# A change to a kernel

A Trainium2 kernel in raw Bass. Each change is traced through the code before it is run; then its result is given, and at the end why.

## The inputs

From the reference program:

~~~python
D_MODEL = 1024
BATCH = 1
SEQ = 256
DEPTH = 2
N_META = 16
N_HEADS = 16
N_KV_HEADS = 4
HEAD_DIM = 64
GROUP = N_HEADS // N_KV_HEADS
WINDOW = 128
BLOCK = 128
ATTN_SCALE = 1.0 / math.sqrt(HEAD_DIM)
Q_DIM = N_HEADS * HEAD_DIM
KV_DIM = N_KV_HEADS * HEAD_DIM
QKV_DIM = Q_DIM + 2 * KV_DIM
NEG_INF = -1e30
NUM_BUCKETS = 32
MAX_EXACT = NUM_BUCKETS // 2
MAX_DISTANCE = 128
RWKV_HEAD = 64
RWKV_HEADS = D_MODEL // RWKV_HEAD
D_DECAY_LORA = 64
D_AAA_LORA = 64
D_GATE_LORA = 160
GN_EPS = 64e-5
D_FF = int(round(8 * D_MODEL / 3 / 256)) * 256
N_EXPERTS = 8
TOP_K = 2
D_FF_EXPERT = 7 * D_MODEL // 2
ALPHA = (2 * DEPTH) ** 0.25
BETA = (8 * DEPTH) ** -0.25
LN_EPS = 1e-5
N_ATTN = (DEPTH + 1) // 2
N_RWKV = DEPTH // 2
kernel_name = "hybrid_swa_sink_rwkv7_moe_deepnorm"
~~~

The reference program's inputs, by name, type and shape:

~~~text
x: float32 [1, 256, 1024]
meta_tokens: float32 [16, 1024]
rel_bias: float32 [32, 16]
ln_mix_g: float32 [2, 1024]
ln_mix_b: float32 [2, 1024]
ln_ffn_g: float32 [2, 1024]
ln_ffn_b: float32 [2, 1024]
attn_w_qkv: float32 [1, 1024, 1536]
attn_b_qkv: float32 [1, 1536]
attn_sinks: float32 [1, 16]
attn_w_o: float32 [1, 1024, 1024]
rwkv_mu: float32 [1, 6, 1024]
rwkv_w0: float32 [1, 1024]
rwkv_w1: float32 [1, 1024, 64]
rwkv_w2: float32 [1, 64, 1024]
rwkv_a0: float32 [1, 1024]
rwkv_a1: float32 [1, 1024, 64]
rwkv_a2: float32 [1, 64, 1024]
rwkv_g1: float32 [1, 1024, 160]
rwkv_g2: float32 [1, 160, 1024]
rwkv_k_k: float32 [1, 1024]
rwkv_k_a: float32 [1, 1024]
rwkv_r_k: float32 [1, 16, 64]
rwkv_w_rkv: float32 [1, 3, 1024, 1024]
rwkv_lnx_g: float32 [1, 1024]
rwkv_lnx_b: float32 [1, 1024]
rwkv_w_o: float32 [1, 1024, 1024]
ffn_w_gu: float32 [1, 1024, 5632]
ffn_w_down: float32 [1, 2816, 1024]
moe_router: float32 [1, 1024, 8]
moe_w_gu: float32 [1, 8, 1024, 7168]
moe_w_down: float32 [1, 8, 3584, 1024]
~~~

## The kernel

This version passes the check below. Parts that the changes do not touch are left out, as marked.

~~~python
from contextlib import ExitStack
import numpy as np
import concourse.bass as bass
from concourse import mybir
from concourse.alu_op_type import AluOpType as ALU
F32, I32 = mybir.dt.float32, mybir.dt.int32
F32R = mybir.dt.float32r
ACT = mybir.ActivationFunctionType
AX = mybir.AxisListType
P = 128
D = 1024
KC = D // P
N_META, SEQ = 16, 256
T = N_META + SEQ
HEADS, KV_HEADS, HD = 16, 4, 64
WINDOW = 128
D_FF, D_FFE, EXPERTS = 2816, 3584, 8
FT, FTE = D_FF // P, D_FFE // P
ALPHA = 4 ** 0.25
LN_EPS, GN_EPS = 1e-5, 64e-5
# ... lines 21 to 34 left out
KN_ALL = 515
# ... lines 36 to 42 left out
CH = 64
N_CH = 1 + SEQ // CH
START = [0] + [N_META + CH * i for i in range(SEQ // CH)]
TEXT = slice(N_META, T)
# ... lines 47 to 101 left out
GROUP = 512
# ... lines 103 to 115 left out
CAP = 96
TOKENS = T - N_META
TT = TOKENS // P
PASSES = -(-TOKENS // CAP)
HALF = EXPERTS // 2 * CAP
JOBS = 2 * KC
# ... lines 122 to 124 left out
def gn_scaled(k):
    return GN_ROOT + (1 if k == 0 else 2 * k)
# ... lines 127 to 132 stand in the diff
NORM_BANK = [4, 4, 0, 4]
BIG_SLOTS_AT, BIG_PUT, BIG_SCATTER = 0, 1, 1
BLK = 32
BLOCKS = CAP // BLK
MASKS = ["low2", "low2T", "upper_eq", "upper"] + [f"off{b}" for b in LEVELS] + ["eye64"]
def build(nc, A, OUT):
    ctx = ExitStack()
    with ctx:
        def sb(name, shape, dtype=F32):
            return ctx.enter_context(nc.sbuf_tensor(name, shape, dtype))
        def sem(name):
            return ctx.enter_context(nc.semaphore(name))
        ring = sb("ring", [P, SLOTS, TILES * P])
        h = sb("h", [P, KC, T])
        with nc.sbuf_tensor("z", [P, KC, T], F32) as z, nc.sbuf_tensor("sq", [P, KC, T], F32) as sq:
            pass
        z_r, sq_r = sb("z_rounded", [P, KC, T], F32R), sb("sq_rounded", [P, KC, T], F32R)
        rstd = sb("rstd", [P, T])
        eye = sb("eye", [P, P])
        ones_d = sb("ones_d", [P, P])
# ... lines 153 to 157 left out
        with nc.sbuf_tensor("arena", [P, ARENA], F32) as arena, nc.sbuf_tensor("spare", [P, SPARE], F32) as spare:
# ... lines 159 to 164 left out
        PS = ctx.enter_context(nc.psum_tensor("PS", [P, 8, 512], F32))
        scratch = nc.dram_tensor("bias_lines", (HEADS, 2 * LINE), F32, kind="Internal").ap()
        def carve(start, *shape, memory=arena):
            n = int(np.prod(shape))
            assert start + n <= memory.shape[1], (start, shape)
            v = memory[:, start:start + n]
            if len(shape) == 1:
                return v
            names = "abcde"[:len(shape)]
            return v.rearrange(f"p ({' '.join(names)}) -> p {' '.join(names)}", **dict(zip(names, shape)))
# ... lines 175 to 192 left out
        bias = carve(4196, HEADS * KN_ALL)
# ... lines 194 to 262 left out
        put = sb("put", [P, EXPERTS, TOKENS], F32R)
# ... lines 264 to 276 left out
        before = next_of(EXPERTS, EXPERTS)
# ... lines 278 to 281 left out
        place = next_of(TT, EXPERTS)
        slot_gate = next_of(EXPERTS)
        most = next_of(1)
        places = next_of(PASSES * CAP + P)
        numbers = places[:, 0:PASSES * CAP]
        tri = places[:, PASSES * CAP:PASSES * CAP + P]
        BIG_AT = ARENA - IN_ARENA * BIG
        assert WORK_AT + taken[0] <= BIG_AT and IN_ROWS * BIG <= 2 * TT * D
# ... lines 290 to 292 left out
        BIG_FREE = [[n for n in range(SL_MOE - SLOTS, SL_MOE)
                     if BIG * i < TILES * P * (n % SLOTS + 1) and TILES * P * (n % SLOTS) < BIG * (i + 1)]
# ... lines 295 to 300 stand in the diff
        hi_free, slab_used = sem("rounded_weights_used"), sem("slab_multiplied")
        first_part, first_hi = [sem(f"first_slab_part{i}") for i in range(3)], sem("first_slab_quarters_rounded")
# ... lines 303 to 313 left out
        hn_ps, hn_hi_set, hn_split = sem("tokens_T_in_psum"), sem("tokens_T_rounded"), sem("tokens_T_split")
        x_ps, x_kept_a, x_kept_v = sem("gathered_in_psum"), sem("gathered_kept_by_scalar"), sem("gathered_kept_by_vector")
# ... lines 316 to 325 left out
        s_bias = [sem(f"bias{t}_loaded") for t in range(len(Q_TILES))]
# ... lines 327 to 334 left out
        zsum = [sem(f"residual{i}_added") for i in range(4)]
        z_front = [sem(f"residual{i}_six_tiles_summed") for i in range(3)]
        ln_pe = [sem(f"ln{i}_sums") for i in range(4)]
        ln_dve = [sem(f"ln{i}_vector_steps") for i in range(4)]
        ln_act = [sem(f"ln{i}_scalar_steps") for i in range(4)]
# ... lines 340 to 352 left out
        picked = sem("picks_built")
        yn_rounded, yn_split = sem("expert_out_rounded"), sem("expert_out_split")
# ... lines 355 to 362 stand in the diff
        block = ctx.enter_context(nc.Block())
        @block.sync
        def _(sp):
            sp.dma_start(rbias[0:33, :], A["rel_bias"]).then_inc(s_attn, 16)
            sp.dma_start(onehot[0:33, :], A["onehot"]).then_inc(s_attn, 16)
            sp.dma_start(h[:, 0:4, :], A["h0"][:, 0:4, :]).then_inc(s_h0, 16)
            sp.dma_start(h[:, 4:KC, :], A["h0"][:, 4:KC, :]).then_inc(s_h0_rest, 16)
            for i in range(4):
                sp.dma_start(quarter(ring[:, 0, :], i), quarter(A["slabs"][0, :, :], i))\
                  .then_inc(loaded[0] if i == 3 else first_part[i], 16)
            for j in range(1, SLOTS):
                if j == SL_WO:
                    for s in s_bias:
                        sp.wait_ge(s, 32)
                sp.dma_start(ring[:, j, :], A["slabs"][j, :, :]).then_inc(loaded[j], 16)
            def more_slabs(first, last, used):
                whole = -(-first // SLOTS), last // SLOTS
                for n in range(first, SLOTS * whole[0]):
                    sp.wait_ge(used, n - SLOTS + 1)
                    sp.dma_start(ring[:, n % SLOTS, :], A["slabs"][n, :, :]).then_inc(loaded[n % SLOTS], 16)
                with sp.Fori(*whole) as i:
                    for j in range(SLOTS):
                        sp.wait_ge(used, SLOTS * i + (j - SLOTS + 1))
# ... lines 386 to 388 left out
                for n in range(SLOTS * whole[1], last):
                    sp.wait_ge(used, n - SLOTS + 1)
                    sp.dma_start(ring[:, n % SLOTS, :], A["slabs"][n, :, :]).then_inc(loaded[n % SLOTS], 16)
# ... lines 392 to 395 left out
            for j in range(len(IN_RING)):
                sp.wait_ge(slab_taken, max(BIG_FREE[j]) + 1)
                load_big(j, j)
            sp.wait_ge(slab_used, SL_MOE)
            for j in range(len(IN_RING), BIG_SLOTS - IN_ROWS):
                load_big(j, j)
            sp.wait_ge(x_ps, JOBS)
            for j in range(BIG_SLOTS - IN_ROWS, BIG_SLOTS):
                load_big(j, j)
            with sp.Fori(1, N_BIG // BIG_SLOTS) as i:
                for j in range(BIG_SLOTS):
                    sp.wait_ge(big_used, BIG_SLOTS * i + (j - BIG_SLOTS + 1))
                    load_big(j, BIG_SLOTS * i + j)
            sp.wait_ge(rt_dve, RT_FLAG)
            with sp.If(sp.value_load(flag[0:1, 0:1]) > 0):
                with sp.Fori(0, PASSES - 1) as i:
                    for j in range(BIG_SLOTS):
                        sp.wait_ge(big_used, N_BIG * i + (N_BIG + j - BIG_SLOTS + 1))
                        if j == BIG_SLOTS - IN_ROWS:
                            sp.wait_ge(x_ps, JOBS * i + 2 * JOBS)
                        load_big(j, j)
                    with sp.Fori(1, N_BIG // BIG_SLOTS) as c:
# ... lines 418 to 427 stand in the diff
            pool.dma_start(sinks[:, :], A["sinks"].broadcast_to([P, HEADS])).then_inc(s_sinks, 16)
            pool.dma_start(vec[:, :], A["vecs"]).then_inc(s_early, 16)
            pool.dma_start(eye[:, :], A["squares"][:, 0:P]).then_inc(s_early, 16)
# ... lines 431 to 436 left out
            for t, (q0, qn, kn) in enumerate(Q_TILES):
                at = 1
                for s, k0, k1 in KEYS[t]:
                    src = bass.AP(tensor=scratch.tensor, offset=s * LINE + T - q0 - qn + k0,
                                  ap=[[1, qn], [2 * LINE, HEADS], [1, k1 - k0]])
                    pool.dma_start(bias_of(t)[0:qn, :, at:at + k1 - k0], src).then_inc(s_bias[t], 16)
                    at = at + k1 - k0
# ... lines 444 to 447 left out
            pool.dma_start(ones_d[:, :], A["squares"][:, P:2 * P]).then_inc(s_const, 16)
            pool.dma_start(same_head[:, :], A["squares"][:, 2 * P:3 * P]).then_inc(s_const, 16)
            pool.dma_start(mean_head[:, :], A["squares"][:, 3 * P:4 * P]).then_inc(s_const, 16)
            pool.dma_start(masks[:, :, :], A["masks"]).then_inc(s_const, 16)
            pool.dma_start(to_head[:, :, :], A["to_head"]).then_inc(s_const, 16)
            pool.dma_start(from_head[:, :, :], A["from_head"]).then_inc(s_const, 16)
# ... lines 454 to 467 left out
            def sum_front(l):
                cols = columns_of(l)
                pool.wait_ge(zsum[l], 2)
                pool.tensor_tensor(out=sq[:, KC - 1, cols], in0=z[:, 0, cols], in1=z[:, 1, cols], op=ALU.add)\
                    .then_inc(z_front[l], 1)
                for m in range(2, FRONT):
                    pool.wait_ge(zsum[l], m + 1)
# ... lines 475 to 479 left out
            pool.dma_start(lora1[:, :, :], A["lora1"]).then_inc(s_lora1, 16)
            pool.dma_start(w2a2, A["lora2"][:, 0, :]).then_inc(s_lora2, 16)
            pool.dma_start(g2[:, :, :], A["lora2"][:, 1:3, :]).then_inc(s_lora2, 16)
# ... lines 483 to 487 left out
            for part, c, *level in order:
# ... lines 489 to 492 left out
                if part == "first":
                    for g in range(2):
                        at = (slice(None), slice(4 * g, 4 * g + 4), slice(0, n))
# ... lines 496 to 498 left out
                    for g in range(2):
                        at = (slice(None), slice(4 * g, 4 * g + 4), slice(0, n))
# ... lines 501 to 503 left out
                elif part == "level":
                    for g in range(2):
                        at = (slice(None), slice(4 * g, 4 * g + 4), slice(0, n))
                        if len(levels_done) >= 2:
                            pool.wait_ge(c_pe, PT[("u", *levels_done[-2], g)])
                        pool.tensor_tensor(out=otm[len(levels_done) % 2][at], in0=ltm[q][at],
                                           in1=mask(f"off{LEVELS[level[0]]}"), op=ALU.mult).then_inc(c_pool, 1)
                    levels_done.append((c, level[0]))
                elif part == "x" and c:
                    at = (slice(None), slice(None), slice(START[c], START[c] + n))
                    pool.tensor_tensor(out=z[at], in0=r_[at], in1=k_[at], op=ALU.mult).then_inc(rk_steps, 1)
                    pool.wait_ge(rk_steps, c)
                    pool.tensor_tensor(out=z[at], in0=z[at], in1=v_all("r_k", n), op=ALU.mult).then_inc(rk_set, 1)
            for m in range(KC):
                pool.wait_ge(gn_dve, GN_NORMED + m)
                pool.tensor_tensor(out=gated_y[:, m, TEXT], in0=r_[:, m, TEXT], in1=g_[:, m, TEXT], op=ALU.mult)\
                    .then_inc(gn_pool, 1)
            sum_front(2)
            pool.wait_ge(slab_used, SL_MOE)
            pool.dma_start(router[:, :, :], A["router"]).then_inc(s_router, 16)
# ... lines 524 to 529 stand in the diff
                def mm(out, w, x, start, stop):
                    return pe.matmul(out, x, w, start=start, stop=stop) if tokens_stay else \
# ... lines 532 to 563 left out
            def layer_norm(l):
                cols = columns_of(l)
                n = (cols.stop - cols.start) // 4
                if l < 3:
                    pe.wait_ge(z_front[l], FRONT - 1)
                    mm = pe.matmul(PS[:, 0, cols], ones_d[:, :], sq[:, KC - 1, cols], start=True, stop=False)
                    if l == 0:
                        mm.then_inc(gu_free, 2)
                    for k in range(FRONT, KC):
                        pe.wait_ge(zsum[l], k + 1)
                        mm = pe.matmul(PS[:, 0, cols], ones_d[:, :], z[:, k, cols], start=False, stop=k == KC - 1)
                    mm.then_inc(ln_pe[l], 1)
                for k in range(KC):
                    pe.wait_ge(ln_act[l], k + 1)
                    for j in range(4):
                        mm = pe.matmul(PS[32 * j:32 * j + 32, 1, 0:n], ones_d[:, 0:32], by_group(sq[:, k, cols])[:, j, :],
                                       start=k == 0, stop=k == KC - 1)
                mm.then_inc(ln_pe[l], 1)
                if l < 3:
                    keep_clock(10, 7)
                pe.wait_ge(ln_dve[l], KC + 2)
                for j in range(4):
                    mm = pe.matmul(PS[:, NORM_BANK[l] + j, 0:n], ones_d[32 * j:32 * j + 1, :], rstd[32 * j:32 * j + 1, 0:n],
                                   start=True, stop=True)
                mm.then_inc(ln_pe[l], 1)
                if l == 1:
                    keep_clock(12, 3)
# ... lines 591 to 642 left out
            def transposes(u):
# ... lines 644 to 648 left out
                for p in range(2):
                    for i, (_, n) in enumerate(parts):
                        at = qn * (len(parts) * p + i)
# ... lines 652 to 752 left out
            for i, (name, m) in enumerate(ITEMS):
                at = slice(P * m, P * (m + 1))
# ... lines 755 to 828 left out
            def per_head(g, b, n_out, width, *pairs, col=0):
                for m in range(4 * g, 4 * g + 4):
                    at = col + CH * (m - 4 * g)
# ... lines 832 to 867 left out
            for part, c, *level in order:
                n, q = tokens_of(c), c % 2
                last = len(levels_of(c)) - 1
                if part == "first":
                    A, B, K, V = (rows_of(x, c) for x in (kk, a_, k_, v_))
# ... lines 873 to 958 left out
            for k in range(KC):
                pe.wait_ge(ln_act[2], LN_READY + k)
# ... lines 961 to 979 left out
            def gather(o):
                def rows_of(j, rows, first):
                    half, k = divmod(j, KC)
                    for t in range(TT):
                        mm = pe.matmul(PS[:, X_BANK[j % 8], 0:HALF], rows[:, t, P * k:P * k + P],
                                       pick[:, t, 4 * half:4 * half + 4, :].rearrange("p e c -> p (e c)"),
                                       start=first and t == 0, stop=not first and t == TT - 1)
                    return mm
                pe.wait_ge(hn_hi_set, TT * o + TT)
# ... lines 989 to 991 left out
                pe.wait_ge(hn_split, TT * o + TT)
                for j in range(2):
                    rows_of(j, hn_lo, False).then_inc(x_ps, 1)
# ... lines 995 to 1000 stand in the diff
                        pe.wait_ge(x_kept_v if j % 2 else x_kept_a, KC * o + (j // 2 - 3))
                    rows_of(j, hn_hi, True)
                    rows_of(j, hn_lo, False).then_inc(x_ps, 1)
            def gates_of_slots(o):
                pe.wait_ge(rt_dve, RT_GATES)
                for e in range(EXPERTS):
                    for t in range(TT):
                        mm = pe.matmul(PS[0:CAP, 4, 2 * EXPERTS * e:2 * EXPERTS * (e + 1)], pick[:, t, e, :],
                                       gates_hl[:, t, :, :].rearrange("p i e -> p (i e)"), start=t == 0, stop=t == TT - 1)
                mm.then_inc(slots_ps, 1)
            def slots_to_tokens(o):
                pe.wait_ge(slots_kept, o + 1)
                for e in range(EXPERTS):
                    for t in range(TT):
                        mm = pe.transpose(PS[0:CAP, 4 + e // 2, TOKENS * (e % 2) + P * t:TOKENS * (e % 2) + P * (t + 1)],
                                          pick[:, t, e, :].bitcast(F32), eye[:, :])
                mm.then_inc(put_ps, 1)
# ... lines 1018 to 1033 stand in the diff
                        for j, piece in w:
                            mm = pe.matmul(out(j, b), x(b), piece, start=first(b), stop=last, skip_group_check=True)
                    return mm
                def quad(j):
                    return slice(BLK * j, BLK * (j + 1))
                def gate_or_up(i, w):
# ... lines 1040 to 1046 stand in the diff
                        pe.wait_ge(gate_used, GROUPS * q + 1)
                    if i % PH == 0 and phase == 3:
                        pe.wait_ge(rows_set, GROUPS * q + 1)
                    for c in range(2):
                        k = 2 * (i % PH) + c
                        mm = pieces(lambda j, b: PS[quad(j), bank + b, 0:PIECE],
                                    lambda b: x_all[:, k, CAP * e + BLK * b:CAP * e + BLK * (b + 1)],
                                    [(j, w[:, PIECE * (QUADS * c + j):PIECE * (QUADS * c + j + 1)]) for j in range(QUADS)],
                                    lambda b: k == 0, k == KC - 1)
# ... lines 1056 to 1062 stand in the diff
                        tiles.setdefault(t, []).append((j, w[:, OUT_PIECE * x:OUT_PIECE * (x + 1)]))
                    for t, parts in tiles.items():
# ... lines 1065 to 1086 left out
            gather(0)
            for e in range(EXPERTS):
# ... lines 1089 to 1107 stand in the diff
                act.wait_ge(loaded[n % SLOTS], 16 * (n // SLOTS + 1))
                if n >= 2:
                    act.wait_ge(hi_free, n - 1)
                    act.wait_ge(slab_taken, n - 1)
                act.activation(w_hi[:, n % 2, :], ring[:, n % SLOTS, :], ACT.Copy).then_inc(hi_set, 1)
            def round_quarter(n, i):
# ... lines 1114 to 1117 left out
                act.activation(quarter(w_hi[:, n % 2, :], i), quarter(ring[:, n % SLOTS, :], i), ACT.Copy)\
                   .then_inc(hi_set if i == 3 else part_hi, 1)
            def layer_norm(l):
                cols = columns_of(l)
                for k in range(KC):
                    act.wait_ge(ln_dve[l], k + 1)
                    act.activation(sq[:, k, cols], z[:, k, cols], ACT.Square).then_inc(ln_act[l], 1)
                act.wait_ge(ln_dve[l], 9)
                n = (cols.stop - cols.start) // 4
                act.activation(rstd[:, 0:n], rstd[:, 0:n], ACT.Sqrt).then_inc(ln_act[l], 1)
                if l == 0:
                    for k in range(KC):
                        act.wait_ge(ln_dve[l], 11 + k)
                        act.activation(h_hi[:, k, :], z[:, k, :], ACT.Identity, bias=v_of(f"b{l}", k))\
                           .then_inc(h_hi_set, 1)
                for k in range(KC):
                    act.wait_ge(ln_dve[l], 11 + k)
                    act.activation(h[:, k, cols], z[:, k, cols], ACT.Identity, bias=v_of(f"b{l}", k))\
                       .then_inc(ln_act[l], 1)
            act.wait_ge(s_h0, 16)
            for k in range(KC):
                if k == 4:
                    act.wait_ge(s_h0_rest, 16)
                act.activation(sq_r[:, k, :], h[:, k, :], ACT.Copy).then_inc(h_hi_set, 1)
# ... lines 1142 to 1149 left out
            for j in range(2):
                act.activation(kx[:, j, 1:T + 1], PS[:, j, 0:T], ACT.Identity, bias=v_of("b_k", j)).then_inc(qkv_kept, 1)
            act.wait_ge(qkv_kept, 2)
            act.wait_ge(s_ones, 2)
            act.activation(kx_last[:, :, 0:17], kx[:, :, 0:17], ACT.Copy).then_inc(qkv_kept, 1)
            act.activation(kx_last[:, :, 17:KN_MAX], kx[:, :, 65:T + 1], ACT.Copy).then_inc(qkv_kept, 1)
# ... lines 1156 to 1166 left out
            def exps(u):
                q0, qn, kn = Q_TILES[UNITS[u][0]]
                act.wait_ge(sc_dve, 2 * (u + 1))
                for p in range(2):
                    a = act.activation(pr[0:qn, u % 4, p, 0:kn + 1], pr[0:qn, u % 4, p, 0:kn + 1], ACT.Exp, scale=-1.0,
                                       bias=mn[0:qn, u % 4, p:p + 1], accum_out=den[0:qn, u % 4, p:p + 1])
# ... lines 1173 to 1233 left out
            for i, (name, m) in enumerate(ITEMS):
# ... lines 1235 to 1237 left out
                out, bias = (cum, "w0") if name == "w" else (a_, "a0")
# ... lines 1239 to 1274 left out
            for part, c, *level in order:
                n, q = tokens_of(c), c % 2
                i = level[0] if level else 0
                at = {"x": 4, "sa": 6, "y": 4, "level": 0, "first": 2}.get(part)
# ... lines 1279 to 1284 left out
                for g in range(2):
# ... lines 1286 to 1296 left out
                    act.activation(out, rows, ACT.Copy).then_inc(c_act, 1)
# ... lines 1298 to 1303 left out
            for m in range(KC):
                act.wait_ge(gn_dve, GN_NORMED + m)
                act.activation(sq[:, m, TEXT], r_[:, m, TEXT], ACT.Square).then_inc(gn_act, 1)
            act.wait_ge(gn_dve, GN_SUM)
            act.activation(rstd[:, 0:CH], rstd[:, 0:CH], ACT.Sqrt).then_inc(gn_act, 1)
            round_slab(SL_O2 + 1)
            for k in range(KC):
                act.wait_ge(gn_dve, gn_out(k))
                act.activation(out_hi[:, k, TEXT], r_[:, k, TEXT], ACT.Copy).then_inc(out_hi_set, 1)
# ... lines 1313 to 1315 left out
            def round_rows(o):
                for t in range(TT):
                    act.wait_ge(hn_ps, TT * o + (t + 1))
                    act.activation(hn_hi[:, t, :].rearrange("p (b c) -> p b c", b=2), PS[:, 2 * t:2 * t + 2, :],
                                   ACT.Copy).then_inc(hn_hi_set, 1)
            def keep_gathered(o):
                for j in range(0, JOBS, 2):
                    half, k = divmod(j, KC)
                    act.wait_ge(x_ps, JOBS * o + (j + 1))
                    act.activation(x_all[:, k, HALF * half:HALF * (half + 1)], PS[:, X_BANK[j % 8], 0:HALF],
                                   ACT.Copy).then_inc(x_kept_a, 1)
            def expert(o, q, e):
                if e:
                    round_out(q - 1, e - 1)
                else:
                    act.wait_ge(put_ps, o + 1)
                    for c in range(2):
                        act.activation(put[0:CAP, 4 * c:4 * c + 4, :].rearrange("p (b e) t -> p b (e t)", b=2),
                                       PS[0:CAP, 4 + 2 * c:6 + 2 * c, :], ACT.Copy).then_inc(put_kept, 1)
# ... lines 1335 to 1339 left out
            def round_out(q, e):
                act.wait_ge(big_used, BIG_EXPERT * q + BIG_EXPERT)
                for j in (0, 2):
                    for b in range(BLOCKS):
                        a = act.activation(*moved(j, b), ACT.Copy)
                    a.then_inc(y_moved_a, 1)
                gate = slot_gate[0:CAP, e:e + 1]
                for i in range(2):
                    at = slice(GROUP * i, GROUP * (i + 1))
# ... lines 1349 to 1363 stand in the diff
                with act.Fori(1, PASSES) as i:
                    round_rows(i)
# ... lines 1366 to 1373 stand in the diff
                def __init__(self, s, n=0):
                    self.s, self.n = s, n
                def step(self, ins):
                    self.n = self.n + 1
                    ins.then_inc(self.s, 1)
                    dve.wait_ge(self.s, self.n)
                def mark(self, ins):
                    self.n = self.n + 1
                    ins.then_inc(self.s, 1)
            tt = lambda o, a, b, op=ALU.mult: dve.tensor_tensor(out=o, in0=a, in1=b, op=op)
# ... lines 1384 to 1389 left out
            def left(lo, x, hi, wait, value, done):
                dve.wait_ge(wait, value)
                tt(lo, x, hi.bitcast(F32), ALU.subtract).then_inc(done, 1)
            def residual(l, base, chunks, cols=slice(0, T), first_bank=0):
                slabs = KC * chunks // TILES
                for n in range(slabs):
                    dve.wait_ge(slab_used, base + n + 1)
                    for m in range(KC):
                        if (chunks * (m + 1) - 1) // TILES == n:
                            dve.scalar_tensor_tensor(out=z[:, m, cols], in0=h[:, m, cols], scalar=ALPHA,
                                                     in1=PS[:, (m + first_bank) % 8, cols],
                                                     op0=ALU.mult, op1=ALU.add).then_inc(zsum[l], 1)
                    if base + n + 2 < SL_MOE and n < slabs - 1:
                        split_slab(base + n + 2)
            def layer_norm(l):
                s = Steps(ln_dve[l])
                dve.wait_ge(ln_pe[l], 1)
                dve.wait_ge(zsum[l], 8 if l < 3 else 4 * EXPERTS + 1)
                cols = columns_of(l)
                for k in range(KC):
                    s.mark(dve.tensor_tensor(out=z[:, k, cols], in0=z[:, k, cols], in1=PS[:, 0, cols], op=ALU.subtract))
                dve.wait_ge(ln_pe[l], 2)
                n, bank = (cols.stop - cols.start) // 4, NORM_BANK[l]
                s.mark(dve.tensor_scalar(rstd[:, 0:n], PS[:, 1, 0:n], LN_EPS, 1.0 / D ** 2, ALU.add, ALU.mult))
                dve.wait_ge(ln_act[l], 9)
                s.step(dve.reciprocal(rstd[:, 0:n], rstd[:, 0:n]))
                dve.wait_ge(ln_pe[l], 3)
                for k in range(KC):
                    s.mark(dve.scalar_tensor_tensor(out=by_group(z[:, k, cols]), in0=by_group(z[:, k, cols]),
                                                    scalar=v_of(f"g{l}", k), in1=PS[:, bank:bank + 4, 0:n],
                                                    op0=ALU.mult, op1=ALU.mult))
                    if l == 0 and k:
                        split_normed(k - 1)
                if l == 0:
                    split_normed(KC - 1)
                    split_slab(SL_GU + 1)
            def split_normed(k):
                dve.wait_ge(h_hi_set, KC + k + 1)
                dve.wait_ge(ln_dve[0], 11 + k)
                dve.scalar_tensor_tensor(out=h_lo[:, k, :], in0=z[:, k, :], scalar=v_of("b0", k),
                                         in1=h_hi[:, k, :].bitcast(F32), op0=ALU.add, op1=ALU.subtract).then_inc(h_split, 1)
# ... lines 1431 to 1622 left out
            def step(ins):
                ins.then_inc(c_dve, 1)
                steps.append(ins)
# ... lines 1626 to 1631 left out
            for part, c, *level in order:
# ... lines 1633 to 1646 left out
                if part == "first":
                    at = MASKS.index("upper_eq")
# ... lines 1649 to 1691 left out
            def scale(k):
# ... lines 1693 to 1734 left out
            def split_rows(o, t):
                dve.wait_ge(hn_hi_set, TT * o + (t + 1))
                two_banks = lambda x: x.rearrange("p (b c) -> p b c", b=2)
                tt(two_banks(hn_lo[:, t, :]), PS[:, 2 * t:2 * t + 2, :], two_banks(hn_hi[:, t, :]).bitcast(F32),
                   ALU.subtract).then_inc(hn_split, 1)
            def build_picks(first, half):
                four = [P, TT, EXPERTS // 2, CAP]
                at = slice(4 * half, 4 * half + 4)
                tt(pick[:, :, at, :], first.unsqueeze(1).unsqueeze(1).broadcast_to(four),
                   place[:, :, at].unsqueeze(3).broadcast_to(four), ALU.is_equal).then_inc(picked, 1)
            def keep_gathered(o):
                for j in range(1, JOBS, 2):
                    half, k = divmod(j, KC)
                    dve.wait_ge(x_ps, JOBS * o + (j + 1))
# ... lines 1749 to 1770 left out
            def keep_slot_gates(o):
                dve.wait_ge(slots_ps, o + 1)
                at = 2 * EXPERTS + 1
                dve.tensor_copy(slot_gate[0:CAP, :], PS[0:CAP, 4, 0:at * EXPERTS - EXPERTS:at]).then_inc(pads, 1)
                dve.wait_ge(pads, o + 1)
                tt(slot_gate[0:CAP, :], slot_gate[0:CAP, :], PS[0:CAP, 4, EXPERTS:at * EXPERTS:at], ALU.add)\
                    .then_inc(slots_kept, 1)
            def split_out(q, e):
# ... lines 1779 to 1783 left out
                for i in range(2):
                    at = slice(GROUP * i, GROUP * (i + 1))
                    dve.wait_ge(yn_rounded, 2 * q + (i + 1))
                    dve.scalar_tensor_tensor(out=yn_lo[0:CAP, at], in0=y_rows[0:CAP, at], scalar=slot_gate[0:CAP, e:e + 1],
                                             in1=yn_hi[0:CAP, at].bitcast(F32), op0=ALU.mult, op1=ALU.subtract)\
# ... lines 1789 to 1798 stand in the diff
                    add_out(q - 1, 0)
                    add_out(q - 1, 1)
                else:
                    keep_slot_gates(o)
                for g in range(GROUPS):
                    dve.wait_ge(gated, GROUPS * q + (g + 1))
                    tt(hid, hid, PS[:, 0:BLOCKS, 0:PIECE]).then_inc(gate_used, 1)
                    dve.wait_ge(gate_used, GROUPS * q + (g + 1))
                    dve.wait_ge(big_used, BIG_EXPERT * q + 2 * PH * (g + 1))
                    tt(hid, hid, PS[:, 3:3 + BLOCKS, 0:PIECE]).then_inc(rows_set, 1)
                    dve.wait_ge(rows_set, GROUPS * q + (g + 1))
# ... lines 1810 to 1816 stand in the diff
            add_out(EXPERTS - 1, 0)
            add_out(EXPERTS - 1, 1)
            with dve.If(dve.value_load(flag[0:1, 0:1]) > 0):
                with dve.Fori(1, PASSES) as i:
                    split_rows(i, 0)
                    split_rows(i, 1)
                    build_picks(numbers[:, bass.ds(CAP * i, CAP)], 0)
                    build_picks(numbers[:, bass.ds(CAP * i, CAP)], 1)
                    keep_gathered(i)
                    for e in range(EXPERTS):
                        expert(i, EXPERTS * i + e, e)
# ... lines 1828 to 1836 stand in the diff
def tiles_of(w):
    k, m = w.shape
    return w.reshape(k // P, P, m // P, P).transpose(2, 0, 1, 3).reshape(-1, P, P)
def gate_up_tiles(w):
    k, f = w.shape
    t = w.reshape(k // P, P, 2, f // 2 // P, P).transpose(3, 2, 0, 1, 4)
    return t.reshape(-1, P, P)
def chunked(v):
    return v.reshape(-1, P).T
def t5_buckets():
    n = np.arange(T)
    f = np.maximum(n, 1).astype(np.float32)
    large = 16 + (np.log(f / np.float32(16)) / np.float32(np.log(8.0)) * np.float32(16)).astype(np.int32)
# ... lines 1850 to 1868 left out
    before = np.broadcast_to((np.arange(8)[None, :] < np.arange(8)[:, None]).astype(np.float32), (P, 8, 8))
# ... lines 1870 to 1883 left out
def layout(x, meta_tokens, rel_bias, ln_mix_g, ln_mix_b, ln_ffn_g, ln_ffn_b, attn_w_qkv, attn_b_qkv, attn_sinks,
# ... lines 1885 to 1904 left out
    lora1 = np.concatenate([rwkv_w1[0], rwkv_a1[0], rwkv_g1[0]], 1).reshape(KC, P, 288).transpose(1, 0, 2)
    lora2 = np.zeros((P, 3, D), np.float32)
    lora2[0:64, 0], lora2[64:, 0] = rwkv_w2[0], rwkv_a2[0]
    lora2[:, 1], lora2[:, 2] = rwkv_g2[0][0:P], np.tile(rwkv_g2[0][P:], (4, 1))
    h0 = np.concatenate([meta_tokens, x[0]], 0)
    return {
        "h0": h0.T.reshape(KC, P, T).transpose(1, 0, 2),
        "slabs": np.concatenate(parts, 0),
        "moe": np.concatenate(moe, 0),
        "vecs": np.concatenate([chunked(v) for v in vecs], 1),
        "rel_bias": np.concatenate([rel_bias[:, order], np.full((1, HEADS), NEG, np.float32)], 0),
        "b_v": bqkv[None, D + 256:],
# ... lines 1917 to 1922 stand in the diff
    import concourse.bacc as bacc
    from concourse.bass_utils import run_bass_kernel_spmd
    nc = bacc.Bacc("TRN2", target_bir_lowering=False, num_devices=1)
# ... lines 1926 to 1932 stand in the diff
~~~

## The check

Each version is built for the chip and then run in the instruction-level simulator with its race detector on. The run must end, and the outputs must be finite and agree with the reference within bounds. A version can fail by a data race, a semaphore race, a deadlock, NaN or inf, wrong values, a read of memory that it has not written, or a refusal by the build. The simulator fills memory that was never written with NaN and refuses most reads of bytes that still belong to an earlier tile.

## Change 1, to the kernel above

~~~diff
--- before.py
+++ after.py
@@ -127,6 +127,7 @@
 def gn_out(k):
     return GN_ROOT + (2 * k + 3 if k < KC - 1 else 2 * KC)
 LN_READY = 10
+LAST_SCALED = 10
 FRONT = 6
 ARENA = 28800
 SPARE = 2496
@@ -295,6 +296,12 @@
                     for i in IN_RING]
         sq_flat = sq_r[:, :, :].rearrange("p k t -> p (k t)")
         pick = sq_flat[:, 0:TT * EXPERTS * CAP].rearrange("p (t e c) -> p t e c", t=TT, e=EXPERTS)
+        z_rows = z[:, :, :].rearrange("p k t -> p (k t)")[:, 0:TT * D].rearrange("p (t d) -> p t d", t=TT)
+        gb = h[:, :, :].rearrange("p k t -> p (k t)")[:, 0:2 * D].rearrange("p (i d) -> p i d", i=2)
+        stats, mean_var = rstd[:, 0:24].rearrange("p (t c) -> p t c", t=TT), rstd[:, 24:28].rearrange("p (t c) -> p t c", t=TT)
+        off_mean, warm = rstd[:, 28:30], rstd[:, 30:31]
+        def last_part(c):
+            return c % TT, slice(GROUP * (c // TT), GROUP * (c // TT + 1))
         yn_hi, yn_lo = sq_flat[:, 0:D], sq_flat[:, D:2 * D]
         loaded = [sem(f"slab_loaded{j}") for j in range(SLOTS)]
         hi_set, slab_taken = sem("slab_rounded"), sem("slab_split")
@@ -355,8 +362,11 @@
         y_moved_a, y_moved_v = sem("out_rows_moved_by_scalar"), sem("out_rows_moved_by_vector")
         slots_ps, slots_kept = sem("slot_gates_in_psum"), sem("slot_gates_kept")
         put_ps, put_kept = sem("puts_in_psum"), sem("puts_kept")
-        summed_again = sem("last_norm_summed_again")
         s_out = sem("out_stored")
+        z_rows_set = sem("scaled_rows_of_tokens_set")
+        s_last_norm = sem("last_norm_rows_loaded")
+        last_dve, last_act = sem("last_norm_vector_steps"), sem("last_norm_scalar_steps")
+        last_pool, last_out_set = sem("last_norm_gpsimd_parts"), sem("last_norm_vector_parts")
         def moved(j, b):
             return (y_rows[BLK * b:BLK * (b + 1), OUT_PIECE * j:OUT_PIECE * (j + 1)],
                     PS[BLK * j:BLK * (j + 1), 6 + b // 2, OUT_PIECE * (b % 2):OUT_PIECE * (b % 2 + 1)])
@@ -418,10 +428,15 @@
                         for j in range(BIG_SLOTS):
                             sp.wait_ge(big_used, N_BIG * i + BIG_SLOTS * c + (N_BIG + j - BIG_SLOTS + 1))
                             load_big(j, BIG_SLOTS * c + j)
-            for k in range(0, KC, 2):
-                sp.wait_ge(ln_act[3], LN_READY + k + 1)
-                sp.dma_start(OUT[:, k:k + 2, :], h[:, k:k + 2, N_META:T]).then_inc(s_out, 16)
-            sp.wait_ge(s_out, 16 * KC // 2)
+            sp.dma_start(gb[:, :, :], A["last_norm"].unsqueeze(0).broadcast_to([P, 2, D])).then_inc(s_last_norm, 16)
+            for c in range(4):
+                t, at = last_part(c)
+                if c % 2:
+                    sp.wait_ge(last_out_set, c // 2 + 1)
+                else:
+                    sp.wait_ge(last_pool, c // 2 + 1)
+                sp.dma_start(OUT[:, t, at], z_rows[:, t, at]).then_inc(s_out, 16)
+            sp.wait_ge(s_out, 16 * 4)
         @block.gpsimd
         def _(pool):
             pool.dma_start(bv[0:1, :], A["b_v"]).then_inc(s_bv, 16)
@@ -524,6 +539,12 @@
             pool.dma_start(before[:, :, :], A["before"]).then_inc(s_router, 16)
             pool.dma_start(places, A["places"][:, 0:PASSES * CAP + P]).then_inc(s_router, 16)
             pool.dma_start(ones[:, :], A["places"][:, PASSES * CAP + P:]).then_inc(s_router, 16)
+            pool.wait_ge(s_last_norm, 16)
+            for c in (0, 2):
+                t, at = last_part(c)
+                pool.wait_ge(last_dve, LAST_SCALED + c)
+                pool.tensor_tensor(out=z_rows[:, t, at], in0=z_rows[:, t, at], in1=gb[:, 1, at], op=ALU.add)\
+                    .then_inc(last_pool, 1)
         @block.tensor
         def _(pe):
             def products(n, b, width, pieces, tokens_stay=False, before=None, whole=True):
@@ -995,6 +1016,8 @@
                 for j in range(2, JOBS):
                     if j == KC:
                         pe.wait_ge(picked, 2 * o + 2)
+                    if j in (2, 4):
+                        pe.wait_ge(z_rows_set, j // 2)
                     if j == 6:
                         pe.wait_ge(rt_dve, RT_FLAG)
                     if j >= 8:
@@ -1018,16 +1041,12 @@
             def scatter(q, e, part):
                 pe.wait_ge(yn_split, 2 * q + (part + 1))
                 bank = 4 + 2 * part
-                for m in range(4 * part, 4 * part + 4):
-                    out = PS[:, bank + m % 4 // 2, TOKENS * (m % 2):TOKENS * (m % 2 + 1)]
-                    pe.matmul(out, yn_hi[0:CAP, P * m:P * m + P], put[0:CAP, e, :], start=True, stop=False)
-                    mm = pe.matmul(out, yn_lo[0:CAP, P * m:P * m + P], put[0:CAP, e, :], start=False, stop=True)
+                at = slice(GROUP * part, GROUP * (part + 1))
+                for t in range(TT):
+                    to = put[0:CAP, e, P * t:P * (t + 1)]
+                    pe.matmul(PS[:, bank + t, :], to, yn_hi[0:CAP, at], start=True, stop=False)
+                    mm = pe.matmul(PS[:, bank + t, :], to, yn_lo[0:CAP, at], start=False, stop=True)
                 mm.then_inc(scattered, 1)
-            def sums_of_last_norm(added):
-                for k in range(KC):
-                    pe.wait_ge(zsum[3], added + k // 2 + 1)
-                    mm = pe.matmul(PS[:, 0, TEXT], ones_d[:, :], z[:, k, TEXT], start=k == 0, stop=k == KC - 1)
-                return mm
             def expert(o, q, e):
                 def pieces(out, x, w, first, last):
                     for b in range(BLOCKS):
@@ -1040,7 +1059,7 @@
                     phase, bank = i // PH, 3 * (i // PH % 2)
                     if i == PH:
                         if e:
-                            pe.wait_ge(zsum[3], 4 * q - 1)
+                            pe.wait_ge(zsum[3], 4 * q - 2)
                         else:
                             pe.wait_ge(put_kept, 2 * o + 2)
                     if i % PH == 0 and phase == 2:
@@ -1056,7 +1075,7 @@
                     return mm
                 def down(i, w):
                     if i == 0 and e:
-                        pe.wait_ge(zsum[3], 4 * q + 1)
+                        pe.wait_ge(zsum[3], 4 * q)
                     first, tiles = BIG // OUT_PIECE * i, {}
                     for x in range(BIG // OUT_PIECE):
                         t, j = divmod(first + x, QUADS)
@@ -1089,19 +1108,16 @@
                 expert(0, e, e)
             scatter(EXPERTS - 1, EXPERTS - 1, 0)
             scatter(EXPERTS - 1, EXPERTS - 1, 1)
-            sums_of_last_norm(4 * EXPERTS - 3).then_inc(ln_pe[3], 1)
             with pe.If(pe.value_load(flag[0:1, 0:1]) > 0):
                 with pe.Fori(1, PASSES) as i:
                     tokens_to_rows(0)
                     tokens_to_rows(1)
-                    pe.wait_ge(zsum[3], 4 * EXPERTS * i + 1)
+                    pe.wait_ge(zsum[3], 4 * EXPERTS * i)
                     gather(i)
                     for e in range(EXPERTS):
                         expert(i, EXPERTS * i + e, e)
                     scatter(EXPERTS * i + (EXPERTS - 1), EXPERTS - 1, 0)
                     scatter(EXPERTS * i + (EXPERTS - 1), EXPERTS - 1, 1)
-                sums_of_last_norm(4 * EXPERTS * PASSES - 3).then_inc(summed_again, 1)
-            layer_norm(3)
         @block.scalar
         def _(act):
             def round_slab(n):
@@ -1349,15 +1365,29 @@
                     act.wait_ge(y_moved_a, 2 * q + (i + 1))
                     act.wait_ge(y_moved_v, 2 * q + (i + 1))
                     act.activation(yn_hi[0:CAP, at], y_rows[0:CAP, at], ACT.Copy, scale=gate).then_inc(yn_rounded, 1)
+            def scale_rows(t):
+                act.wait_ge(hn_split, t + 1)
+                return act.activation(z_rows[:, t, :].rearrange("p (b c) -> p b c", b=2), PS[:, 2 * t:2 * t + 2, :],
+                                      ACT.Copy, scale=ALPHA)
+            def last_norm():
+                act.wait_ge(last_dve, LAST_SCALED - 3)
+                act.activation(mean_var[:, :, 1], mean_var[:, :, 1], ACT.Sqrt).then_inc(last_act, 1)
+                for c in range(4):
+                    t, at = last_part(c)
+                    act.wait_ge(last_dve, LAST_SCALED - 1)
+                    act.activation(z_rows[:, t, at], z_rows[:, t, at], ACT.Identity, bias=off_mean[:, t:t + 1],
+                                   scale=mean_var[:, t, 1:2]).then_inc(last_act, 1)
             round_rows(0)
-            act.activation(z[:, :, TEXT], h[:, :, TEXT], ACT.Copy, scale=ALPHA).then_inc(zsum[3], 1)
             act.wait_ge(rt_dve, RT_EXP)
             act.activation(ex[:, :, :], ex[:, :, :], ACT.Exp).then_inc(rt_act, 1)
+            scale_rows(0).then_inc(z_rows_set, 1)
             act.wait_ge(rt_act, 1)
             act.activation(hid[:, 0, 0:1], ex[:, 0, 0:1], ACT.Sigmoid)
+            scale_rows(1).then_inc(z_rows_set, 1)
             keep_gathered(0)
             for e in range(EXPERTS):
                 expert(0, e, e)
+            act.activation(warm, warm, ACT.Sqrt)
             round_out(EXPERTS - 1, EXPERTS - 1)
             act.wait_ge(rt_dve, RT_FLAG)
             with act.If(act.value_load(flag[0:1, 0:1]) > 0):
@@ -1366,8 +1396,9 @@
                     keep_gathered(i)
                     for e in range(EXPERTS):
                         expert(i, EXPERTS * i + e, e)
+                    act.activation(warm, warm, ACT.Sqrt)
                     round_out(EXPERTS * i + (EXPERTS - 1), EXPERTS - 1)
-            layer_norm(3)
+            last_norm()
         @block.vector
         def _(dve):
             class Steps:
@@ -1789,10 +1820,9 @@
                        .then_inc(yn_split, 1)
             def add_out(q, part):
                 dve.wait_ge(scattered, 2 * q + (part + 1))
-                for i in range(2):
-                    m = 4 * part + 2 * i
-                    at = z[:, m:m + 2, N_META:T]
-                    tt(at, at, PS[:, 4 + 2 * part + i, :].rearrange("p (m t) -> p m t", m=2), ALU.add).then_inc(zsum[3], 1)
+                for t in range(TT):
+                    at = z_rows[:, t, GROUP * part:GROUP * (part + 1)]
+                    tt(at, at, PS[:, 4 + 2 * part + t, :], ALU.add).then_inc(zsum[3], 1)
             def expert(o, q, e):
                 if e:
                     split_out(q - 1, e - 1)
@@ -1810,7 +1840,7 @@
                     dve.transpose(hid_T[:, g, :, :].rearrange("p b c -> p (b c)"), hid.rearrange("p b c -> p (b c)"))\
                        .then_inc(hidT_set, 1)
             keep_gathered(0)
-            dve.wait_ge(zsum[3], 1)
+            dve.wait_ge(z_rows_set, TT)
             for e in range(EXPERTS):
                 expert(0, e, e)
             split_out(EXPERTS - 1, EXPERTS - 1)
@@ -1828,9 +1858,43 @@
                     split_out(EXPERTS * i + (EXPERTS - 1), EXPERTS - 1)
                     add_out(EXPERTS * i + (EXPERTS - 1), 0)
                     add_out(EXPERTS * i + (EXPERTS - 1), 1)
-                dve.wait_ge(summed_again, 1)
-                dve.wait_ge(zsum[3], 4 * EXPERTS * PASSES + 1)
-            layer_norm(3)
+                dve.wait_ge(zsum[3], 4 * EXPERTS * PASSES)
+            dve.wait_ge(zsum[3], 4 * EXPERTS)
+            s = Steps(last_dve)
+            for c in range(4):
+                t, at = last_part(c)
+                ins = dve.bn_stats(out=stats[:, t, 6 * (c // TT):6 * (c // TT) + 6], in_=z_rows[:, t, at])
+                if c == 3:
+                    s.step(ins)
+                else:
+                    s.mark(ins)
+            for t in range(TT):
+                ins = dve.bn_aggr(out=mean_var[:, t, :], in_=stats[:, t, :])
+                if t:
+                    s.step(ins)
+                else:
+                    s.mark(ins)
+            s.step(dve.tensor_scalar(mean_var[:, :, 1], mean_var[:, :, 1], LN_EPS, None, ALU.add))
+            dve.wait_ge(last_act, 1)
+            s.step(dve.reciprocal(mean_var[:, :, 1], mean_var[:, :, 1]))
+            s.step(dve.scalar_tensor_tensor(out=off_mean, in0=mean_var[:, :, 0], scalar=-1.0, in1=mean_var[:, :, 1],
+                                            op0=ALU.mult, op1=ALU.mult))
+            assert s.n == LAST_SCALED - 1
+            dve.wait_ge(s_last_norm, 16)
+            def scale_part(c):
+                t, at = last_part(c)
+                dve.wait_ge(last_act, c + 2)
+                s.mark(tt(z_rows[:, t, at], z_rows[:, t, at], gb[:, 0, at]))
+            def shift_part(c):
+                t, at = last_part(c)
+                dve.wait_ge(last_dve, LAST_SCALED + c)
+                tt(z_rows[:, t, at], z_rows[:, t, at], gb[:, 1, at], ALU.add).then_inc(last_out_set, 1)
+            scale_part(0)
+            scale_part(1)
+            shift_part(1)
+            scale_part(2)
+            scale_part(3)
+            shift_part(3)
 def slabs_of(tiles):
     n = tiles.shape[0] // TILES
     return tiles.reshape(n, TILES, P, P).transpose(0, 2, 1, 3).reshape(n, P, TILES * P)
@@ -1917,6 +1981,7 @@
         "sinks": attn_sinks[:, order],
         "lora1": lora1, "lora2": lora2,
         "router": moe_router[0].reshape(KC, P, EXPERTS).transpose(1, 0, 2),
+        "last_norm": np.stack([ln_ffn_g[1], ln_ffn_b[1]], 0),
         **constants(),
     }
 def kernel(**inputs):
@@ -1926,7 +1991,7 @@
     arrays = {f"in_{n}": np.ascontiguousarray(a) for n, a in
               layout(**{n: np.asarray(a) for n, a in inputs.items()}).items()}
     A = {n[3:]: nc.dram_tensor(n, a.shape, F32, kind="ExternalInput").ap() for n, a in arrays.items()}
-    out = nc.dram_tensor("out", (P, KC, SEQ), F32, kind="ExternalOutput").ap()
+    out = nc.dram_tensor("out", (P, TT, D), F32, kind="ExternalOutput").ap()
     build(nc, A, out)
     got = run_bass_kernel_spmd(nc, [arrays], core_ids=[0]).results[0]["out"]
-    return np.ascontiguousarray(got.transpose(2, 1, 0).reshape(1, SEQ, D))
+    return np.ascontiguousarray(got.transpose(1, 0, 2).reshape(1, SEQ, D))
~~~

### Trace

1. Hunks in order.
   - `LAST_SCALED = 10` is added.
   - Views are added. `z_rows` covers z as [P,2,1024] and `gb` covers h as [P,2,1024]. `stats`, `mean_var`, `off_mean` and `warm` sit in rstd columns 0–30. `last_part` is defined.
   - One semaphore is removed and six are added.
   - sync: `gb` is loaded, then four output stores replace the old ones.
   - gpsimd: two adds of `gb[:, 1]`.
   - PE gather gets waits on `z_rows_set`. Scatter is turned to tokens × D. The waits on `zsum[3]` shift by one. The last norm's sums go.
   - ACT: `scale_rows`, `last_norm` and the `warm` Sqrt.
   - DVE: `add_out` on `z_rows`, and the norm by `bn_stats`/`bn_aggr`.
   - Host: a `last_norm` input, and out becomes (P, TT, D).

2. View sizes. z and h hold 8·272 = 2176 floats per partition, and 2·1024 = 2048 fits. `stats` takes 0:24 as [2,12], `mean_var` 24:28 as [2,2], `off_mean` 28:30, `warm` 30:31: disjoint, inside 272. `last_part(0..3)` gives (t0, 0:512), (t1, 0:512), (t0, 512:1024), (t1, 512:1024), so every part is covered once.

3. Does the `gb` load overwrite h while it is still read? It has no wait of its own. Before it, sync passes `big_used` waits up to N_BIG − BIG_SLOTS, which expert matmuls increment; these follow `gather(0)`, which needs `hn_hi_set`, which needs the transposes of h. In the flagged branch PE reads h again in `tokens_to_rows` for i = 1, 2. Sync's loop runs `Fori(0, 2)`, and its last wait is about 3·N_BIG − BIG_SLOTS, past the gather of pass 2. MATMULs complete in program order by the Trainium skill's TensorE page. The old ACT read of h for z is gone. h is safe.

4. `scale_rows(t)` on ACT reads banks 2t, 2t+1 after `hn_split >= t+1`, so DVE's read of those banks is over: no ACT–DVE collision. PE's next writes there: jobs 0 and 1 run their hi half before the `hn_split` wait, so in the passing code X_BANK[0:2] must lie outside the banks that DVE's `split_rows` may still read. Jobs 2 and 4 wait `z_rows_set` 1 and 2. The values of X_BANK are left out; waits at 2 and 4 match pairs 0–1 and 2–3, and from job 4 on all four banks are released. For o > 0 the semaphore stays at 2, correct because z_rows is not rebuilt.

5. Can the new wait lock? PE job 2 needs ACT's `scale_rows(0)`, which sits after `rt_dve >= RT_EXP`. DVE makes the routing steps before its own `keep_gathered(0)`, and ACT's `keep_gathered(0)` comes after both `scale_rows`. No printed line makes RT_EXP depend on job 2 or later. The routing lines themselves are left out.

6. z before `z_rows`: it formerly took `z[:, :, TEXT]` at an earlier point on ACT, and the flat view adds the 16 meta columns. The last printed readers of z are layer norm 2 on ACT itself, and DVE before that. No printed line uses the meta columns later.

7. Scatter: `to` = put[0:96, e, 128t:128t+128] is stationary, yn_hi[0:96, 512] is moving, output [128,512] fp32, exactly one bank. For part 0, t = 0,1 gives banks 4,5; for part 1, banks 6,7, the same banks per part as before. Both operands are fp32r-typed as before. yn columns 512·part match `yn_split >= 2q+part+1`. Each bank has one group, opened by start=True and closed before the next.

8. `zsum[3]` starts at 0 and grows 2 per `add_out`. For q = 1: the wait at i == PH is 2 = part 0 of expert 0, freeing banks 4,5; at `down` it is 4, freeing 6,7. For q = 7: 26 and 28. Pass i = 1 waits 32, i = 2 waits 64. The end is 32, or 96 = 4·8·3. Consistent. DVE waits `z_rows_set` 2 before the first add. The add for expert q+1 follows scatter, which follows PE's `zsum` wait, so the in-place chain is ordered.

9. Norm on DVE: the wait `zsum[3] >= 32` (or 96) covers the read after the adds on the same engine. `last_dve`: bn_stats 1–4, with a wait at 4; bn_aggr 5, 6, with a wait; eps 7. ACT waits 10−3 = 7, does Sqrt, `last_act` = 1. Reciprocal 8, off_mean 9, and the assert holds. bn_stats takes 512 elements, and two groups of 6 make the 12 that bn_aggr takes. The Trainium skill does not say a length limit. The result is biased mean and variance over 1024; off_mean = −mean·rstd.

10. ACT's four Identity calls wait `last_dve >= 9` and raise `last_act` to 2..5. `scale_part(c)` waits c+2. Its marks are 10, 11, 12, 13 in order 0,1,2,3, with shift_part raising another semaphore. gpsimd waits 10 and 12 for c = 0, 2; `shift_part` waits 11 and 13 for 1, 3. Each threshold names that part's multiply. All SBUF, so gpsimd is legal. `s_last_norm` guards `gb` on both engines.

11. Stores: c = 0 waits last_pool 1, c = 1 last_out_set 1, c = 2 last_pool 2, c = 3 last_out_set 2. s_out reaches 64. The host's transpose(1,0,2) gives token 128t+p, matching P·t slices of put.

12. `warm` reads rstd column 30: never written? Layer norm 2 has n = 256/4 = 64, and writes `rstd[:, 0:64]` on all partitions, positive after the reciprocal, so Sqrt is finite. DVE's `stats` at 0:24 do not touch column 30. In the flagged loop the second `warm` follows ACT's own `y_moved_a` wait after the first. Closed.

13. Removed blocks: PE's last sums, `summed_again` and all four layer_norm(3) calls go together, so no waiter stays behind. Legality: pointer bias and scale on Identity are [P,1]; `tensor_scalar` with one op and None uses immediates. Six new semaphores less one: the total is not printed, and 256 exist.

14. Weighing: no printed step fails. The riskiest new access is ACT's read of banks 0–3 in `scale_rows` beside the gather's writes, closed by `pe.wait_ge(z_rows_set, j // 2)`; next is the `gb` load over h, closed by the `big_used` waits. What remains are X_BANK's order and the one-op builder calls. A pass is forecast.

Verdict before the run: it passes the check (chance of passing: 80 in 100).

### Result

The version passed the check. It also gave the right result on a Trainium2 chip.

## Why change 1 passed

A near version failed with a data race:

~~~text
RaceCondition: Single-core race (core 0)
WRITE(put) without proper synchronization with prior op WRITE(spare) that updates last_norm_rows_loaded to 16, but this WRITE only waited on last_norm_rows_loaded >= 0. The prior op is SDMA packets on SWDGE queue 0 (qPoolDynamic) engines 0,1,2,3,4,5,6,7,8,9,10,11,12,13,14,15 (#29 on engine 0).
Prior Instruction I-676 :  PL DMACopy wait:S[gathered_in_psum]>=16 out=[dt.float32@spare_set:[[2496, 128], [1, 2048]]] in=[dt.float32@in_last_norm_set:[[0, 128], [1, 2048]]] queue=qPoolDynamic mode=Copy oob_is_err=True cce_op=AluOpType.bypass single_packet=False ant_dge_precooked=False  update:S[last_norm_rows_loaded]+=16
[cut]
~~~

From that version to this one:

~~~diff
--- before.py
+++ after.py
@@ -298,5 +298,5 @@
         pick = sq_flat[:, 0:TT * EXPERTS * CAP].rearrange("p (t e c) -> p t e c", t=TT, e=EXPERTS)
         z_rows = z[:, :, :].rearrange("p k t -> p (k t)")[:, 0:TT * D].rearrange("p (t d) -> p t d", t=TT)
-        gb = carve(0, 2, D, memory=spare)
+        gb = h[:, :, :].rearrange("p k t -> p (k t)")[:, 0:2 * D].rearrange("p (i d) -> p i d", i=2)
         stats, mean_var = rstd[:, 0:24].rearrange("p (t c) -> p t c", t=TT), rstd[:, 24:28].rearrange("p (t c) -> p t c", t=TT)
         off_mean, warm = rstd[:, 28:30], rstd[:, 30:31]
@@ -429,4 +429,5 @@
                             sp.wait_ge(big_used, N_BIG * i + BIG_SLOTS * c + (N_BIG + j - BIG_SLOTS + 1))
                             load_big(j, BIG_SLOTS * c + j)
+            sp.dma_start(gb[:, :, :], A["last_norm"].unsqueeze(0).broadcast_to([P, 2, D])).then_inc(s_last_norm, 16)
             for c in range(4):
                 t, at = last_part(c)
@@ -539,6 +540,4 @@
             pool.dma_start(places, A["places"][:, 0:PASSES * CAP + P]).then_inc(s_router, 16)
             pool.dma_start(ones[:, :], A["places"][:, PASSES * CAP + P:]).then_inc(s_router, 16)
-            pool.wait_ge(x_ps, JOBS)
-            pool.dma_start(gb[:, :, :], A["last_norm"].unsqueeze(0).broadcast_to([P, 2, D])).then_inc(s_last_norm, 16)
             pool.wait_ge(s_last_norm, 16)
             for c in (0, 2):
~~~

The easiest place to break is the `gb` load: 2048 floats per partition land in memory that earlier work used.

In the near version `gb = carve(0, 2, D, memory=spare)`, loaded from the gpsimd queue after `pool.wait_ge(x_ps, JOBS)`, the `gathered_in_psum >= 16` of I-676. The message says a WRITE(put) hit the bytes of that WRITE(spare) having waited only on `last_norm_rows_loaded >= 0`. So `put` shares bytes with `spare`; `spare` is opened beside `arena` in a `with` that closes before `PS` is allocated, and `put` is allocated later (some lines between are left out). The writer of `put` is likely ACT's copies that raise `put_kept`. They wait on `put_ps`, and no printed line there waits on `s_last_norm`.

Here `gb` is a view of `h`, which `sb("h", ...)` holds until the build ends, so `put` gets no DMA. The load sits on sync behind the `big_used` waits, up to N_BIG − BIG_SLOTS, or 3·N_BIG − BIG_SLOTS with the flag set. Expert matmuls raise `big_used` after `gather`, which waits on `hn_hi_set`, hence on the row transposes. Readers of `gb` wait on `s_last_norm` at 16.

The rule, that a write needs proper synchronization with a prior DMA's write to the same bytes, comes from the message. The load on `h` without the `big_used` waits: not run.

The trace in hindsight. Step 3 decided it: it ordered the `gb` load after the reads of h through the `big_used` waits, and its totals recount correctly. It did not see the `spare`/`put` sharing, which does not matter in the traced version, because `gb` is not in `spare` there.

Step 13 is false: "all four layer_norm(3) calls" are three, on PE, ACT and DVE; its conclusion stands.

Step 3's reads of h in `tokens_to_rows`, step 4's X_BANK order, step 5's routing and step 12's `n = 256/4` rest on left-out lines. The simulator pass settles the first doubts only for the paths that it ran, with these inputs. It also shows that the build accepts the `bn_stats` length and the one-op `tensor_scalar` with None. The chip run gave the right result too.

To carry over. When a late load is placed in reused memory, check which tensors own those bytes under other names, and that the load waits for the last reader and any later writer waits for the load.
